# A change to a kernel

A Trainium2 kernel in Tile. Each change is traced through the code before it is run; then its result is given, and at the end why.

## The inputs

From the reference program:

~~~python
D_MODEL = 1024
BATCH = 1
SEQ = 128
DEPTH = 2
DEC_BATCH = 1
DEC_SEQ = 512
PAST_LEN = 128
GRID_W = 64
ROPE_BASE = 10000.0
EPS = 1e-6
NEG_INF = -1e30
Q_BLOCK = 128
N_BRANCH = 4
BRANCH_W = 256
A_HEADS = 4
A_KV_HEADS = 2
A_GROUP = A_HEADS // A_KV_HEADS
A_HD = 64
A_WINDOW = 128
A_SCALE = A_HD ** -0.5
B_HEADS = 4
B_Q_RANK = 192
B_KV_RANK = 128
B_NOPE = 64
B_ROPE = 32
B_VD = 64
B_SCALE = (B_NOPE + B_ROPE) ** -0.5
C_GROUPS = 4
C_GW = 64
C_WINDOWS = (2, 4, 8, 16)
D_HEADS = 4
D_DK = 64
D_DV = 64
D_CONV = 5
D_CHUNK = 64
FF_RAW = -(-8 * D_MODEL // 3)
D_FF = -(-FF_RAW // 256) * 256
IN_SIZES = (A_HEADS * A_HD, A_KV_HEADS * A_HD, A_KV_HEADS * A_HD,
            B_Q_RANK, B_KV_RANK, B_ROPE,
            C_GROUPS * C_GW,
            D_HEADS * (2 * D_DK + D_DV), D_HEADS * D_DV, 2 * D_HEADS, 2 * D_HEADS,
            N_BRANCH * D_MODEL)
P_IN = sum(IN_SIZES)
kernel_name = 'hybrid_prefix_diffusion_step'
~~~

The reference program's inputs, by name, type and shape:

~~~text
x_prompt: float32 [1, 128, 1024]
x_sample: float32 [1, 512, 1024]
cache_a_k: float32 [1, 2, 128, 2, 64]
cache_a_v: float32 [1, 2, 128, 2, 64]
cache_b_ckv: float32 [1, 2, 128, 128]
cache_b_krope: float32 [1, 2, 128, 32]
state_d_fwd: float32 [1, 2, 4, 64, 64]
state_d_bwd: float32 [1, 2, 4, 64, 64]
c: float32 [1, 1024]
c_ctx: float32 [1024]
w_mod: float32 [2, 1024, 6144]
b_mod: float32 [2, 6144]
g_pre1: float32 [2, 1024]
g_post1: float32 [2, 1024]
g_pre2: float32 [2, 1024]
g_post2: float32 [2, 1024]
w_in: float32 [2, 1024, 6256]
a_sink: float32 [2, 4]
b_g_cq: float32 [2, 192]
b_g_ckv: float32 [2, 128]
b_w_uq: float32 [2, 192, 384]
b_w_ukv: float32 [2, 128, 512]
c_w_pool: float32 [2, 4, 64, 64]
c_scale: float32 [2, 256]
d_conv: float32 [2, 5, 768]
d_a_log: float32 [2, 2, 4]
d_dt_bias: float32 [2, 2, 4]
d_g_norm: float32 [2, 64]
w_br: float32 [2, 4, 256, 1024]
w_o: float32 [2, 1024, 1024]
w_up: float32 [2, 1024, 5632]
w_down: float32 [2, 2816, 1024]
~~~

## The kernel

This version passes the check below. Parts that the changes do not touch are left out, as marked.

~~~python
from itertools import chain
import numpy as np
import concourse.bass as bass
import concourse.tile as tile
from concourse import mybir
F32 = mybir.dt.float32
F32R = mybir.dt.float32r
I32 = mybir.dt.int32
AF = mybir.ActivationFunctionType
ALU = mybir.AluOpType
AX = mybir.AxisListType
PSUM = mybir.MemoryType.PSUM if hasattr(mybir, "MemoryType") else bass.MemoryType.PSUM
D = 1024
KT = 8
NS = 512
NTOK = 640
NT = 5
DEPTH = 2
HV = ((0, 320), (320, 320))
D_FF = 2816
FT = D_FF // 128
FGROUPS = ((0, 8), (8, 15), (15, 22))
BQ, BKV = 192, 128
EPS = 1e-6
A_SC = 64 ** -0.5
B_SC = 96 ** -0.5
C_AQ, C_AK, C_TM, C_CIN, C_QKV, C_Z, C_AB, C_GATE = 0, 256, 384, 864, 1120, 1888, 2144, 2160
NEG = -1e30
BLK = 32
MSTR = 129 * 128
SLOT = 1280
TG = 648
PRI = 4000
BG = 3
CONV_POOL = ()
O_ID, O_LE, O_GE = 0, 128, 256
O_LVL = 384
O_ONE = O_LVL + 128
CW = O_ONE + 128
O_GT, O_LT = CW, CW + 128
O_AM = CW + 256
O_PA, O_PB = O_AM + 256, O_AM + 384
CALL = O_PB + 32
RS_S1 = -2.0 ** (-1 / 3)
RS_S0 = -(3 / 8 * 2.0 ** (-1 / 3)) ** 0.2
RS_F = RS_S0 ** 2, RS_S1 ** 2
RS_SEED = 1597463007.0 - 2.0 ** 31 + float(np.log2(-RS_S0)) * 2.0 ** 23
def host_constants():
# ... lines 49 to 72 left out
    for dim, o in ((64, 0), (32, 2)):
# ... lines 74 to 78 left out
        if dim == 64:
            rope[:, 0], rope[:, 1] = np.tile(cs, (2, 1)), np.tile(sn, (2, 1))
# ... lines 81 to 87 left out
            rc[(gi % 2) * 64:(gi % 2) * 64 + 64, gi // 2, o:o + T] = (np.float32(1) / (hi - lo).astype(np.float32))
    return c, rope, rc
def bc(ap, axis, n):
    a = ap.unsqueeze(axis)
    shape = list(a.shape)
    shape[axis] = n
    return a.to_broadcast(shape)
class Step:
    def __init__(self, nc, tc, pools, I, O):
        self.nc, self.tc, self.I, self.O = nc, tc, I, O
        self.sb, self.psp, self.dr = pools
        self.n = 0
        self.dma = nc.sync
        self.bg = None
    def name(self, s):
        self.n += 1
        return f"{s}_{self.n}"
    BUFS = dict(raw=2, whi=3, wlo=3, acc=4, tg=2, cv=2, oh=4, X=2, T=2, U=4, V=2, P=2, dt=2, st=4)
    PSB = dict(g=3, s=2, c=1, t=1, o=1)
    def t(self, tag, shape, dt=F32, bufs=None):
        n = self.name(tag)
        return self.sb.tile(list(shape), dt, name=n, tag=tag, bufs=bufs or self.BUFS.get(tag, 1))
    def ps(self, tag):
        return self.psp.tile([128, 512], F32, name=self.name("ps" + tag), tag="ps" + tag, bufs=self.PSB[tag])
    def mm(self, out, lhsT, rhs, start=True, stop=True):
        self.nc.tensor.matmul(out, lhsT, rhs, start=start, stop=stop, skip_group_check=True)
    def tr(self, out, in_):
        k = in_.shape[0]
        base = in_.base_partition() if hasattr(in_, "base_partition") else 0
        self.nc.tensor.transpose(out, in_, self.ident[base:base + k, base:base + k])
    def wchunk(self, parts, a, b, tags=("whi", "wlo")):
        nc = self.nc
        raw = self.t("raw", [128, 1024])
        rv = raw[:, :a * b].rearrange("p (a b) -> p a b", b=b)
        for sl, src in parts:
            self.dma.dma_start(rv[:, :, sl], src)
        hi, lo = (self.t(t, [128, 1024 if t[0] == "w" else SLOT], F32R)[:, :a * b] for t in tags)
        nc.scalar.activation(hi, raw[:, :a * b], AF.Copy)
        nc.vector.tensor_tensor(lo, raw[:, :a * b], hi, op=ALU.subtract)
        return hi.rearrange("p (a b) -> p a b", b=b), lo.rearrange("p (a b) -> p a b", b=b)
    def wchunk1(self, src):
        nc = self.nc
        raw = self.t("raw", [128, 1024])[:, :512]
        self.dma.dma_start(raw, src.rearrange("p k c -> p (k c)"))
        w = self.t("oh", [128, SLOT], F32R)[:, :1024].rearrange("p (a c) -> p a c", a=2)
        nc.scalar.activation(w[:, 0, :], raw, AF.Copy)
        nc.vector.tensor_tensor(w[:, 1, :], raw, w[:, 0, :], op=ALU.subtract)
        return w[:, 0:1, :], w[:, 1:2, :]
    def split(self, hi, lo, src, scale=None):
        nc = self.nc
        if scale is None:
            nc.scalar.activation(hi, src, AF.Copy)
            nc.vector.tensor_tensor(lo, src, hi, op=ALU.subtract)
        else:
            nc.scalar.activation(hi, src, AF.Copy, scale=scale)
            nc.vector.scalar_tensor_tensor(lo, src, scale, hi, op0=ALU.mult, op1=ALU.subtract)
    def fm(self, outs, w, h, nk, halves=(0, 1)):
        (whi, wlo), (hhi, hlo) = w, h
        for hf in halves:
            out, (o, sz) = outs[hf], HV[hf]
            for k in range(nk):
                for y, (wt, ht) in enumerate(((whi, hhi), (whi, hlo), (wlo, hhi))):
                    self.mm(out, wt(k), ht(k)[:, o:o + sz], k == 0 and y == 0, k == nk - 1 and y == 2)
    def fm_h(self, wch, hh, bank="g", outs=None, halves=(0, 1)):
        whi, wlo = wch
        if outs is None:
            outs = [self.ps(bank)[:, :320] for _ in HV]
        self.fm(outs, (lambda k: whi[:, k, :], lambda k: wlo[:, k, :]),
                (lambda k: hh[0][:, k, :], lambda k: hh[1][:, k, :]), KT, halves)
        return outs
    def tmm(self, out, w, kws, hs, khs, tok, first, last):
        whi, wlo = w
        hhi, hlo = hs
        n = len(kws)
        for x, (kw, kh) in enumerate(zip(kws, khs)):
            a, b = hhi(kh)[:, tok * 128:tok * 128 + 128], hlo(kh)[:, tok * 128:tok * 128 + 128]
            for y, (l, r) in enumerate(((a, whi[:, kw, :]), (a, wlo[:, kw, :]), (b, whi[:, kw, :]))):
                self.mm(out, l, r, first and x == 0 and y == 0, last and x == n - 1 and y == 2)
    def follow(self, ins, prev):
        self.tc.add_manual_dep(ins.ins, prev.ins.name,
                               mybir.DependencyInfo(mybir.DependencyClass.Sync, mybir.DependencyReason.DATA),
                               reason="order")
    def rsqrt(self, dst, ss, scale, eps=EPS):
        nc = self.nc
        sh = list(dst.shape)
# ... lines 173 to 175 left out
        def square():
            if sh[1:] == [1]:
                nc.vector.tensor_scalar(u, y, y, v, op0=ALU.mult, op1=ALU.mult)
            else:
                nc.vector.tensor_tensor(u, y, y, op=ALU.mult)
                nc.vector.tensor_tensor(u, u, v, op=ALU.mult)
        nc.vector.tensor_scalar(v, ss, scale, eps, op0=ALU.mult, op1=ALU.add)
        nc.vector.tensor_scalar(y.bitcast(I32), v.bitcast(I32), -0.5, RS_SEED, op0=ALU.mult, op1=ALU.add)
        square()
# ... lines 185 to 203 left out
    def mod_begin(self, l):
        I = self.I
        M = dict(l=l, ga=self.dr.tile([2, 2, 1024], F32, name=self.name("ga")))
        M["gp"] = self.t("gp", [128, 2, KT], bufs=2)
        for w, n in enumerate(("g_pre1", "g_pre2")):
            self.dma.dma_start(M["gp"][:, w, :], I[n][l].rearrange("(k p) -> p k", p=128))
        M["A"] = self.t("modA", [128, 2, 2, KT], bufs=2)
        M["B"] = self.t("modB", [128, 2, 2, KT], bufs=2)
        return M
    def mod_bias(self, l, g):
        row = self.t("cv", [128, TG])[:, :512]
        for j in range(4):
            self.dma.dma_start(row[32 * j:32 * j + 32, :],
                               self.I["b_mod"][l, g * 2048 + j * 512:g * 2048 + j * 512 + 512].partition_broadcast(32))
        return row
    def mod_group(self, M, g, bank, tr_tag, tags=("raw",)):
        nc, I, l = self.nc, self.I, M["l"]
        pb = self.ps(bank)
        row = self.mod_bias(l, g) if g == 0 else None
        n = 0
        for k in range(KT):
            for hf in range(2):
                tg = tags[n % len(tags)]
                n += 1
                raw = self.t(tg, [128, 1024 if tg == "raw" else SLOT])[:, :1024]
# ... lines 229 to 237 left out
        yield
    def mod_group_v(self, M, g, bank, tr_tag):
        nc, I, l = self.nc, self.I, M["l"]
        pb = self.ps(bank)
        for j in range(4):
            acc = self.t("P", [128, SLOT])[:, :1024].rearrange("p (s c) -> p s c", s=2)
# ... lines 244 to 260 left out
    def mod_finish(self, M, g, pb, row, tr_tag):
# ... lines 262 to 268 left out
        for kind, which, j0 in ops:
# ... lines 270 to 278 left out
        if g:
# ... lines 280 to 286 left out
            for jj in range(2):
                self.dma.dma_start(M["ga"][g - 1, :, jj * 512:jj * 512 + 512], gr[32 * (j0 + jj):32 * (j0 + jj) + 2, :])
    def prenorm(self, i, x, M, which, hh):
        nc = self.nc
        s = 0 if i < 4 else 1
        xn = self.t("P", [128, SLOT])[:, :1024]
        ss = self.t("ss", [128, 1], bufs=4)
        r = self.t("rr", [128, 1], bufs=4)
        nc.scalar.activation(xn, x, AF.Square, accum_out=ss)
        self.rsqrt(r, ss, 1.0 / D)
        nc.scalar.activation(xn, x, AF.Copy, scale=r)
        tps = [self.ps("t"), self.ps("c")]
        h32 = xn.rearrange("p (k t) -> p k t", k=KT)
        for k in range(KT):
            self.tr(tps[k // 4][:, (k % 4) * 128:(k % 4) * 128 + 128], h32[:, k, :])
        sl = slice(i * 128, i * 128 + 128)
        for q in range(2):
            for k in range(4 * q, 4 * q + 4):
                a, b = M["A"][:, which, s, k:k + 1], M["B"][:, which, s, k:k + 1]
                tp = tps[q][:, (k % 4) * 128:(k % 4) * 128 + 128]
                if k % 2:
                    nc.scalar.activation(h32[:, k, :], tp, AF.Identity, bias=b, scale=a)
                else:
                    nc.vector.tensor_scalar(h32[:, k, :], tp, a, b, op0=ALU.mult, op1=ALU.add)
            ks = slice(4 * q, 4 * q + 4)
            nc.scalar.activation(hh[0][:, ks, sl], h32[:, ks], AF.Copy)
            eng = nc.gpsimd if q == 0 else nc.vector
            eng.tensor_tensor(hh[1][:, ks, sl], h32[:, ks], hh[0][:, ks, sl], op=ALU.subtract)
    def first_norm(self, x_in, hh, mod, M):
        nc = self.nc
        xt = [self.t("X", [128, 2 * SLOT]).rearrange("p (k t) -> p k t", k=4) for _ in range(2)]
        for i in range(NT):
            x = self.x_load(x_in, i)
            xn = self.t("P", [128, SLOT])[:, :1024]
            ss = self.t("ss", [128, 1], bufs=4)
            r = self.t("rr", [128, 1], bufs=4)
            nc.scalar.activation(xn, x, AF.Square, accum_out=ss)
            self.rsqrt(r, ss, 1.0 / D)
            nc.scalar.activation(xn, x, AF.Copy, scale=r)
            tps = [self.ps("t"), self.ps("c")]
            for k in range(KT):
                self.tr(tps[k // 4][:, (k % 4) * 128:(k % 4) * 128 + 128], xn[:, k * 128:k * 128 + 128])
            for q, cp in enumerate((nc.scalar.copy, nc.vector.tensor_copy)):
                cp(xt[q][:, :, i * 128:i * 128 + 128], tps[q].rearrange("p (k t) -> p k t", k=4))
            for _ in range(3):
                next(mod, None)
        for _ in mod:
            pass
        pre = [self.tm_chunk(0, c) for c in range(2)]
        for k in range(KT):
            v = xt[k // 4][:, k % 4, :]
# ... lines 338 to 342 left out
            eng.tensor_tensor(hh[1][:, k, :], v, hh[0][:, k, :], op=ALU.subtract)
        return pre
    def new_h(self):
        return self.t("hhi", [128, KT, NTOK], F32R), self.t("hlo", [128, KT, NTOK], F32R)
    def load_G(self, M, which):
        out = []
        for s in range(2):
            g = self.t("oh", [128, SLOT])[:, :1024]
            self.dma.dma_start(g, M["ga"][which, s].partition_broadcast(128))
            out.append(g)
        return out
    def layer_consts(self, l):
        nc, I, dma = self.nc, self.I, self.dma
        L = {}
# ... lines 357 to 381 left out
        L["taps"] = taps
        return L
    def w_in(self, l, c0, n):
        return self.I["w_in"][l][:, c0:c0 + n].rearrange("(k p) c -> p k c", p=128)
    def tm_chunk(self, l, c):
        ks = slice(2 * c, 2 * c + 2)
        return self.wchunk([(slice(0, 480), self.w_in(l, C_TM, 480)[:, ks, :]),
                            (slice(480, 496), self.w_in(l, C_AB, 16)[:, ks, :])], 2, 496)
    def proj_tm(self, l, hh, pre):
        tmx = self.t("X", [128, 2 * SLOT])
        hs = (lambda k: hh[0][:, k, :], lambda k: hh[1][:, k, :])
        ps = [self.ps(t) for t in "gggss"]
        for c in range(4):
            ch = pre[c] if c < len(pre) else self.tm_chunk(l, c)
            for i in range(NT):
                self.tmm(ps[i][:, :496], ch, (0, 1), hs, (2 * c, 2 * c + 1), i, c == 0, c == 3)
        out = []
        for i in range(NT):
            t = tmx[:, i * 496:i * 496 + 496]
            self.nc.scalar.copy(t, ps[i][:, :496])
            out.append(t)
        ab = tmx[:, :NT * 496].rearrange("p (i c) -> p i c", c=496)[:, :, 480:496]
        return out, ab
    def fm_tile(self, l, hh, c0):
        ch = self.wchunk([(slice(0, 128), self.w_in(l, c0, 128))], KT, 128)
        r = self.fm_h(ch, hh)
        if self.bg:
            for _ in range(BG):
                next(self.bg, None)
        return r
    def mixer_c(self, l, hh, L):
        nc = self.nc
        W = 680
        rc = self.t("V", [128, SLOT])[:, :1280].rearrange("p (a t) -> p a t", a=2)
        self.dma.dma_start(rc, self.I["rcnt"])
        hi = self.t("oh", [128, SLOT], F32R)[:, :1280].rearrange("p (a t) -> p a t", a=2)
        lo = self.t("oh", [128, SLOT], F32R)[:, :1280].rearrange("p (a t) -> p a t", a=2)
        for a in range(2):
            ps = self.fm_tile(l, hh, C_CIN + a * 128)
            x = self.t("T", [128, SLOT])
            wp = x[:, 704:832]
            nc.gpsimd.memset(wp, 0.0)
            for g in range(2):
                self.dma.dma_start(wp[64 * g:64 * g + 64, 64 * g:64 * g + 64], self.I["c_w_pool"][l, 2 * a + g])
            for s, n in ((0, 8), (520, 16), (664, 16)):
                nc.gpsimd.memset(x[:, s:s + n], 0.0)
            nc.scalar.copy(x[:, 8:328], ps[0])
            nc.scalar.copy(x[:, 328:520], ps[1][:, :192])
            nc.scalar.copy(x[:, 536:664], ps[1][:, 192:320])
            r = self.t("P", [128, SLOT])
            nc.vector.memset(r[:, 664:680], 0.0)
            n1 = 679
            nc.vector.tensor_tensor(r[:, :n1], x[:, :n1], x[:, 1:n1 + 1], op=ALU.add)
            if a == 0:
                steps = ((64, 128, 2),)
            else:
                steps = ((0, 128, 2), (0, 128, 4), (64, 128, 8))
            for p0, p1, d in steps:
                n1 = 680 - 2 * d
                nc.vector.tensor_tensor(r[p0:p1, :n1], r[p0:p1, :n1], r[p0:p1, d:n1 + d], op=ALU.add)
            y = self.t("P", [128, SLOT])
            for g in range(2):
                w = (2, 4, 8, 16)[2 * a + g]
                sl = slice(64 * g, 64 * g + 64)
                for o, b, n in ((0, 8, NS), (NS, 536, 128)):
                    nc.vector.tensor_tensor(y[sl, o:o + n], r[sl, b - w // 2:b - w // 2 + n], rc[sl, a, o:o + n], op=ALU.mult)
            for o, b, n in ((0, 8, NS), (NS, 536, 128)):
                nc.vector.tensor_tensor(y[:, o:o + n], y[:, o:o + n], x[:, b:b + n], op=ALU.subtract)
            for o, n in HV:
                p = self.ps("t")[:, :320]
                self.mm(p, wp, y[:, o:o + n])
                nc.scalar.activation(hi[:, a, o:o + n], p, AF.Copy, scale=L["csc"][:, a:a + 1])
                nc.vector.scalar_tensor_tensor(lo[:, a, o:o + n], p, L["csc"][:, a:a + 1], hi[:, a, o:o + n],
                                               op0=ALU.mult, op1=ALU.subtract)
        return hi, lo
    def mixer_a(self, l, hh, L, tm):
        nc, I, O = self.nc, self.I, self.O
        q = self.t("T", [128, SLOT]).rearrange("p (g t) -> p g t", g=2)
        sl1 = self.t("T", [128, SLOT])
        qr = sl1[:, :1024].rearrange("p (g t) -> p g t", g=2)
        ck, cvt = sl1[:, 1024:1152], sl1[:, 1152:1280]
        sl2 = self.t("U", [128, SLOT])
# ... lines 464 to 468 left out
        for g in range(2):
            ch = self.wchunk([(slice(0, 64), wq[:, :, g * 64:g * 64 + 64]),
                              (slice(64, 128), wq[:, :, 128 + g * 64:192 + g * 64])], KT, 128)
            ps = self.fm_h(ch, hh)
            for p, (o, n) in zip(ps, HV):
                nc.scalar.copy(q[:, g, o:o + n], p)
        ps = self.fm_tile(l, hh, C_AK)
        for p, (o, n) in zip(ps, HV):
            nc.scalar.copy(k[:, o:o + n], p)
        self.dma.dma_start(ckt, I["cache_a_k"][0, l].rearrange("t h d -> t (h d)"))
        self.dma.dma_start(cvt, I["cache_a_v"][0, l].rearrange("t h d -> t (h d)"))
# ... lines 480 to 497 left out
        for i in range(NT):
            if i < 4:
                kb = [j for j in (i - 1, i + 1, i) if 0 <= j < 4]
                nb = len(kb) + 1
            else:
                kb, nb = [4], 1
            W = nb * 128
            qs = slice(i * 128, i * 128 + 128)
            for h in range(4):
# ... lines 507 to 529 left out
                for c in range(nb):
                    self.tr(tp[:, c * 128:c * 128 + 128], pt[:, c * 128:c * 128 + 128])
                nc.scalar.copy(pT[:, :W], tp[:, :W])
                vs = slice(64 * (h // 2), 64 * (h // 2) + 64)
                if h % 2 == 0:
                    opv = self.ps("o")
                po = opv[64 * (h % 2):64 * (h % 2) + 64, 0:128]
                for c in range(nb):
                    v = cvt[:, vs] if (i < 4 and c == nb - 1) else tm[kb[c]][:, vs]
                    self.mm(po, v, pT[:, c * 128:c * 128 + 128], c == 0, c == nb - 1)
                if h % 2:
                    ov = opv[:, 0:128]
                    nc.scalar.copy(hi[:, h // 2, qs], ov)
                    self.a_done = nc.vector.tensor_tensor(lo[:, h // 2, qs], ov, hi[:, h // 2, qs], op=ALU.subtract)
        return hi, lo
    def mixer_b(self, l, L, tm):
        nc, I, O = self.nc, self.I, self.O
        ss = self.t("b_ss", [128, NT, 2])
        rr = self.t("b_rr", [128, NT, 2])
        for i in range(NT):
# ... lines 550 to 586 left out
        R = slice(64, 96)
# ... lines 588 to 602 left out
        def rope(dst, src):
            p = self.ps("t")
            self.mm(p[R, :], permB[R, :], src)
            tmp = self.t("dt", [128, 512])
            nc.vector.tensor_tensor(tmp[R, :NS], p[R, :], rpt[R, 1, :], op=ALU.mult)
            nc.gpsimd.tensor_tensor(dst, src, rpt[R, 0, :], op=ALU.mult)
            nc.vector.tensor_tensor(dst, dst, tmp[R, :NS], op=ALU.add)
# ... lines 610 to 618 left out
        for h in range(4):
# ... lines 620 to 630 left out
            for o, n in ((0, 512), (512, 256)):
                p = self.ps("s")
                self.mm(p[0:64, :n], wukv[:, h * 128:h * 128 + 64], ckvT[:, o:o + n])
                self.follow(nc.scalar.copy(kc[0:64, o:o + n], p[0:64, :n]), self.a_done)
            self.follow(nc.gpsimd.tensor_copy(kc[R, :], krc[R, :768]), self.a_done)
            ob, oc = 64 * (h % 2), h // 2
# ... lines 637 to 641 left out
            for i in range(NT):
# ... lines 643 to 667 left out
                for c in range(min(4, W // 128)):
                    self.tr(tp[:, c * 128:c * 128 + 128], pt[:, c * 128:c * 128 + 128])
                nc.scalar.copy(pT[:, :min(W, 512)], tp[:, :min(W, 512)])
                if W > 512:
                    self.tr(po[:, 128:256], pt[:, 512:640])
                    nc.vector.tensor_copy(pT[:, 512:640], po[:, 128:256])
                for c, j in enumerate(vl):
                    self.mm(po[o2, :128], vb[:, j, vs], pT[:, c * 128:c * 128 + 128], c == 0, c == len(vl) - 1)
                nc.scalar.copy(hi[o2, oc, qs], po[o2, :128])
                nc.vector.tensor_tensor(lo[o2, oc, qs], po[o2, :128], hi[o2, oc, qs], op=ALU.subtract)
        return hi, lo
    def gdn_scalars(self, L, ab):
        nc = self.nc
        G = {}
# ... lines 682 to 717 left out
            nc.scalar.activation(kg[:, :, d * 4:d * 4 + 4], pv[:, 2 + d], AF.Exp)
        nc.scalar.activation(el, pv[:, 4], AF.Exp)
        nc.vector.tensor_tensor(kg, kg, be, op=ALU.mult)
        return dict(be=be, g2=g2.bitcast(F32), eg=eg, kg=kg, el=el)
    def proj_d(self, l, hh, L):
        nc = self.nc
        for pr in range(2):
            for w in range(3):
                ps = self.fm_tile(l, hh, C_QKV + w * 256 + pr * 128)
                x = self.t("tg", [128, TG])
                for s, n in ((0, 2), (514, 2), (644, 4)):
                    nc.gpsimd.memset(x[:, s:s + n], 0.0)
                nc.scalar.copy(x[:, 2:322], ps[0])
                nc.scalar.copy(x[:, 322:514], ps[1][:, :192])
                nc.scalar.copy(x[:, 516:644], ps[1][:, 192:320])
                a = self.t("cv", [128, TG])
                tp = L["taps"][:, w * 2 + pr, :]
                eng = nc.gpsimd if w in CONV_POOL else nc.vector
                eng.tensor_scalar(a[:, :642], x[:, 0:642], tp[:, 0:1], None, op0=ALU.mult)
                for j in range(1, 5):
                    eng.scalar_tensor_tensor(a[:, :642], x[:, j:j + 642], tp[:, j:j + 1], a[:, :642], op0=ALU.mult, op1=ALU.add)
                nc.scalar.activation(x[:, 0:642], a[:, :642], AF.Tanh, scale=0.5)
                nc.vector.scalar_tensor_tensor(a[:, :642], x[:, 0:642], 1.0, a[:, :642], op0=ALU.add, op1=ALU.mult)
                self.dma.dma_start(self.xd[l, pr, w, :, 0:512], a[:, 0:512])
                self.dma.dma_start(self.xd[l, pr, w, :, 512:640], a[:, 514:642])
        for pr in range(2):
            ps = self.fm_tile(l, hh, C_Z + pr * 128)
            sz = self.t("tg", [128, TG])
            for p, (o, n) in zip(ps, HV):
                nc.scalar.activation(sz[:, o:o + n], p, AF.Tanh, scale=0.5)
                nc.vector.scalar_tensor_tensor(sz[:, o:o + n], sz[:, o:o + n], 1.0, p, op0=ALU.add, op1=ALU.mult)
            self.dma.dma_start(self.xd[l, pr, 3], sz[:, 0:640])
    def mixer_d(self, l, L, G, pr, hi, lo):
        nc, I, O = self.nc, self.I, self.O
        v4 = lambda t: t.rearrange("p i (h c) -> p i h c", h=2)
        qk = self.t("V", [128, SLOT]).rearrange("p (a i c) -> p a i c", a=2, c=128)
        vv = self.t("V", [128, SLOT])[:, :640].rearrange("p (i c) -> p i c", c=128)
        qh_, kh_ = qk[:, 0], qk[:, 1]
        for w, dst in enumerate((qh_, kh_, vv)):
# ... lines 757 to 764 left out
            if w < 2:
                sq = self.t("P", [128, SLOT])[:, :640].rearrange("p (i c) -> p i c", c=128)
                nc.scalar.activation(sq, dst, AF.Square)
                ss = self.t("d_ss", [128, 10], bufs=2)
                rr = self.t("d_rr", [128, 10], bufs=2)
                nc.vector.tensor_reduce(ss, sq.rearrange("p i (h c) -> p (i h) c", c=64), axis=AX.X, op=ALU.add)
                self.rsqrt(rr, ss, 0.25)
                nc.vector.tensor_scalar(rr, rr, 0.5 * 64 ** -0.5 if w == 0 else 0.5, None, op0=ALU.mult)
                xv = dst.rearrange("p i (h c) -> p (i h) c", c=64)
# ... lines 774 to 776 left out
        XT = Xm.rearrange("p d (i h) c -> p d h i c", h=2)
        aT = self.t("X", [128, 2 * SLOT]).rearrange("p (d h i c) -> p d h i c", d=2, h=2, c=128)
        for i in range(NT):
# ... lines 780 to 783 left out
            eD, mb, kq = w[:, 0:512], w[:, 512:1024], w[:, 1024:1280]
            nc.scalar.copy(kq, p[:, :256])
            dp = self.ps("o")
            for d in range(2):
# ... lines 788 to 808 left out
        U, tmp = (x.rearrange("p (r c) -> p r c", c=BLK) for x in (pb, pt))
        blocks = lambda z: (z.rearrange("(b q) -> b q", q=BLK * 129)[:, :BLK * 128]
                            .rearrange("b (r c) -> b r c", c=128)[:, :, 0:BLK])
        P = slice(0, 40), slice(64, 104)
# ... lines 813 to 840 left out
        for d in range(2):
            tt = self.t("TU"[d], [128, SLOT])
            TT = tt.rearrange("p (m c) -> p m c", c=128)
            T = self.t("TU"[d], [128, SLOT]).rearrange("p (m c) -> p m c", c=128)
# ... lines 845 to 856 left out
                p = self.ps("to"[d])[:, :n * 128].rearrange("p (m c) -> p m c", c=128)
# ... lines 858 to 870 left out
                p = self.ps("to"[d])[:, :n * 64].rearrange("p (m c) -> p m c", c=64)
# ... lines 872 to 879 left out
            for i in range(NT):
# ... lines 881 to 885 left out
                self.tr(p[:, 256:384], kq[:, i, 128:256])
                nc.scalar.copy(uw[:, i, :], p[:, 0:256])
                nc.vector.tensor_copy(kq[:, i, 128:256], p[:, 256:384])
        seen = set()
        St = [None, None]
        H = slice(0, 64), slice(64, 128)
        for n in range(NT):
            for d in range(2):
# ... lines 894 to 901 left out
                S = St[d]
                pc = self.ps("c" if d == 0 else "o")
                vp = self.t("vp", [128, 128], bufs=2)
                if S is not None:
                    self.mm(pc[:, 0:128], uw[:, i, 128:256], S)
                    nc.vector.tensor_tensor(vp, uw[:, i, 0:128], pc[:, 0:128], op=ALU.subtract)
# ... lines 908 to 912 left out
                for h in range(2):
                    new = pc[H[h], 128 + 64 * h:192 + 64 * h]
                    if S is not None:
                        nc.vector.scalar_tensor_tensor(S2[H[h], H[h]], S[H[h], H[h]],
                                                       G["el"][H[h], i, d * 2 + pr:d * 2 + pr + 1], new,
                                                       op0=ALU.mult, op1=ALU.add)
                    else:
                        nc.vector.tensor_copy(S2[H[h], H[h]], new)
                if S is not None:
                    self.mm(pc[:, 256:384], kq[:, i, 128:256], S, True, False)
                for h in range(2):
                    self.mm(pc[:, 256 + 64 * h:320 + 64 * h], aT[:, d, h, i, :], vp[:, H[h]], S is None, True)
                if i not in seen:
                    nc.scalar.copy(ob[:, i, :], pc[:, 256:384])
                else:
                    nc.vector.tensor_tensor(ob[:, i, :], ob[:, i, :], pc[:, 256:384], op=ALU.add)
                seen.add(i)
                St[d] = S2
                if n == 0:
                    for h in range(2):
                        self.dma.dma_start(O["new_state_d_fwd" if d == 0 else "new_state_d_bwd"][0, l, 2 * pr + h],
                                           S2[H[h], H[h]])
        sz = self.t("cv", [128, TG])
        self.dma.dma_start(sz[:, 0:640], self.xd[l, pr, 3])
        sq = self.t("P", [128, SLOT])[:, :640]
        of = ob.rearrange("p i c -> p (i c)")
        nc.scalar.activation(sq, of, AF.Square)
        ss = self.t("o_ss", [128, 10], bufs=2)
        rr = self.t("o_rr", [128, 10], bufs=2)
        nc.vector.tensor_reduce(ss, sq.rearrange("p (n c) -> p n c", c=64), axis=AX.X, op=ALU.add)
        self.rsqrt(rr, ss, 1.0 / 64)
        ov = of.rearrange("p (n c) -> p n c", c=64)
        nc.vector.tensor_tensor(ov, ov, bc(rr, 2, 64), op=ALU.mult)
        p, p1 = self.ps("t"), self.ps("o")
        for i in range(NT):
            self.tr(p[:, i * 128:i * 128 + 128] if i < 4 else p1[:, 0:128], ob[:, i, :])
        nc.vector.scalar_tensor_tensor(sz[:, 0:512], p, L["gn"], sz[:, 0:512], op0=ALU.mult, op1=ALU.mult)
        nc.vector.scalar_tensor_tensor(sz[:, 512:640], p1[:, 0:128], L["gn"], sz[:, 512:640], op0=ALU.mult, op1=ALU.mult)
        self.split(hi[:, pr, :], lo[:, pr, :], sz[:, 0:640])
    def gate(self, l, hh, m, n):
        gp = self.fm_tile(l, hh, C_GATE + m * D + n * 128)
        tg = self.t("tg", [128, TG])[:, :NTOK]
        for p, (o, sz) in zip(gp, HV):
            self.nc.scalar.activation(tg[:, o:o + sz], p, AF.Tanh, scale=0.5)
        return tg
    def gates_ahead(self, l, hh, m):
        for n in range(KT):
            self.dma.dma_start(self.gd[l, n], self.gate(l, hh, m, n))
    def gates(self, l, hh, m, br, acc, first, mix, ahead=False):
        nc = self.nc
        wb = {}
        for n in range(KT):
            if n % 4 == 0:
                wb = self.wchunk([(slice(0, 512), self.I["w_br"][l, m][:, n * 128:n * 128 + 512]
                                   .rearrange("(k p) c -> p k c", p=128))], 2, 512)
            if ahead:
                tg = self.t("tg", [128, TG])[:, :NTOK]
                self.dma.dma_start(tg, self.gd[l, n])
            else:
                tg = self.gate(l, hh, m, n)
            bp = [self.ps("g")[:, :320] for _ in HV]
            cs = slice((n % 4) * 128, (n % 4) * 128 + 128)
            self.fm(bp, (lambda k: wb[0][:, k, cs], lambda k: wb[1][:, k, cs]),
                    (lambda k: br[0][:, k, :], lambda k: br[1][:, k, :]), 2)
            a = acc[n // 2][:, n % 2, :]
            for p, (o, sz) in zip(bp, HV):
                dst = a if first else tg
                nc.vector.scalar_tensor_tensor(dst[:, o:o + sz], tg[:, o:o + sz], 1.0, p, op0=ALU.add, op1=ALU.mult)
            if not first:
                nc.gpsimd.tensor_tensor(a, a, tg, op=ALU.add)
            if mix is not None:
                mh, ml = mix[n]
                self.split(mh, ml, a, 0.5)
    def x_load(self, src, i):
        x = self.t("V", [128, SLOT])[:, :1024]
        self.dma.dma_start(x, src(i))
        return x
    def out_proj(self, l, mix, M, xsrc, xdst, hh2):
        nc = self.nc
        G = self.load_G(M, 0)
        hs = (lambda k: mix[k][0], lambda k: mix[k][1])
        w = self.I["w_o"][l].rearrange("(k p) c -> p k c", p=128)
        ps = [self.ps(t) for t in "gggss"]
        for c in range(4):
            ch = self.wchunk([(slice(0, 512), w[:, 2 * c:2 * c + 2, 0:512])], 2, 512)
            for i in range(NT):
                self.tmm(ps[i], ch, (0, 1), hs, (2 * c, 2 * c + 1), i, c == 0, c == 3)
        t0, ss = [], []
        for i in range(NT):
            if i % 2 == 0:
                tt = self.t("acc", [128, SLOT])
            t = tt[:, (i % 2) * 512:(i % 2) * 512 + 512]
            nc.scalar.copy(t, ps[i])
            s = self.t("o_s2", [128, 2], bufs=6)
            j = self.t("tg", [128, TG])[:, :NTOK]
            nc.scalar.activation(j[:, :512], t, AF.Square, accum_out=s[:, 0:1])
            t0.append(t)
            ss.append(s)
        chs = [self.wchunk([(slice(0, 512), w[:, 2 * c:2 * c + 2, 512:1024])], 2, 512,
                           ("whi", "wlo") if c < 3 else ("oh", "oh")) for c in range(4)]
        for i in range(NT):
            p = self.ps("g")
            for c in range(4):
                self.tmm(p, chs[c], (0, 1), hs, (2 * c, 2 * c + 1), i, c == 0, c == 3)
            x = self.post(i, t0[i], p, ss[i], G, xsrc, xdst, M, 1, hh2)
        head = self.ffn_head(l, hh2)
        self.prenorm(4, x, M, 1, hh2)
        return head
    def post(self, i, t0, t1, s, G, xsrc, xdst, M, which, hh2):
        nc = self.nc
        x = self.x_load(xsrc, i)
        g = G[0 if i < 4 else 1]
        j = self.t("tg", [128, TG])[:, :NTOK]
        nc.scalar.activation(j[:, :512], t1, AF.Square, accum_out=s[:, 1:2])
        r = self.t("rr", [128, 1], bufs=4)
        sa = self.t("ss", [128, 1], bufs=4)
        nc.vector.tensor_tensor(sa, s[:, 0:1], s[:, 1:2], op=ALU.add)
        self.rsqrt(r, sa, 1.0 / D)
        nc.vector.scalar_tensor_tensor(t0, t0, r, g[:, 0:512], op0=ALU.mult, op1=ALU.mult)
        nc.vector.scalar_tensor_tensor(j[:, :512], t1, r, g[:, 512:1024], op0=ALU.mult, op1=ALU.mult)
        nc.gpsimd.tensor_tensor(x[:, 0:512], x[:, 0:512], t0, op=ALU.add)
        nc.vector.tensor_tensor(x[:, 512:1024], x[:, 512:1024], j[:, :512], op=ALU.add)
        self.dma.dma_start(xdst(i), x)
        if hh2 is not None and i < 4:
            self.prenorm(i, x, M, which, hh2)
        return x
    def up_chunk(self, l, c0):
        return self.wchunk([(slice(0, 128), self.I["w_up"][l][:, c0:c0 + 128].rearrange("(k p) c -> p k c", p=128))], KT, 128)
    def ffn_head(self, l, hh):
        head = {}
        for n, up in ((0, 0), (0, 1), (1, 0)):
            ch = self.up_chunk(l, up * D_FF + n * 128)
            p = self.ps("s" if up else "g")[:, :320]
            self.fm_h(ch, hh, outs=[p, None], halves=(0,))
            head[n, up] = ch, p
        return head
    def ffn(self, l, hh, head, M, Mn, xsrc, xdst, hh2, filler):
        step = lambda: next(filler, None) if filler is not None else None
        nc, I = self.nc, self.I
        wd = I["w_down"][l].rearrange("(k p) c -> p k c", p=128)
        ys = []
        G = None
        for gi, (f0, f1) in enumerate(FGROUPS):
            nf = f1 - f0
            parts = {}
            for nm in ("hi", "lo"):
                if nm == "hi":
                    tl = [self.t("X", [128, 2 * SLOT], F32R)[:, :2560].rearrange("p (a t) -> p a t", a=4) for _ in range(2)]
                else:
                    tl = [self.t(tg, [128, SLOT], F32R)[:, :1280].rearrange("p (a t) -> p a t", a=2)
                          for tg in ("T", "T", "U", "U")]
                per = 4 if nm == "hi" else 2
                parts[nm] = [tl[n // per][:, n % per, :] for n in range(nf)]
            for n in range(nf):
                gu = []
                for up in range(2):
                    bank = "s" if up else "g"
                    if gi == 0 and (n, up) in head:
                        ch, p = head[n, up]
                        outs = [p, self.ps(bank)[:, :320]]
                        self.fm_h(ch, hh, outs=outs, halves=(1,))
                    else:
                        outs = self.fm_h(self.up_chunk(l, up * D_FF + (f0 + n) * 128), hh, bank)
                    gu.append(outs)
                    step()
                gp, up = gu
                s = self.t("tg", [128, TG])[:, :NTOK]
                for p, (o, sz) in zip(gp, HV):
                    nc.scalar.activation(s[:, o:o + sz], p, AF.Silu)
                for p, (o, sz) in zip(up, HV):
                    nc.vector.tensor_tensor(s[:, o:o + sz], s[:, o:o + sz], p, op=ALU.mult)
                self.split(parts["hi"][n], parts["lo"][n], s)
            hs = (lambda k: parts["hi"][k], lambda k: parts["lo"][k])
            kc = [(k, min(k + 2, nf)) for k in range(0, nf, 2)]
            last = gi == len(FGROUPS) - 1
            for half in range(2):
                co = half * 512
                mk = lambda a, b: self.wchunk([(slice(0, 512), wd[:, f0 + a:f0 + b, co:co + 512])], b - a, 512)
                if gi == 0 and half == 0:
                    for i in range(NT):
                        if i < 4:
                            ys.append(self.t("acc", [128, SLOT])[:, :1024])
                        else:
                            ys.append(self.t("oh", [128, SLOT])[:, :1024])
                if last and half == 1:
                    G = self.load_G(M, 1)
                    chs = [mk(a, b) if b - a == 2 else self.wchunk1(wd[:, f0 + a:f0 + b, co:co + 512]) for a, b in kc]
                    for i in range(NT):
                        p = self.ps("g")
                        for ci, (a, b) in enumerate(kc):
                            self.tmm(p, chs[ci], range(b - a), hs, range(a, b), i, ci == 0, ci == len(kc) - 1)
                        y = ys[i]
                        nc.vector.tensor_tensor(y[:, 512:], y[:, 512:], p, op=ALU.add)
                        x = self.post(i, y[:, :512], y[:, 512:], self.ffs[i], G, xsrc, xdst, Mn, 0, hh2)
                    if hh2 is not None:
                        self.prenorm(4, x, Mn, 0, hh2)
                else:
                    ps = [self.ps(b) for b in ("ssctg" if half == 0 else "ggssc")]
                    for ci, (a, b) in enumerate(kc):
                        ch = mk(a, b)
                        step()
                        for i in range(NT):
                            self.tmm(ps[i], ch, range(b - a), hs, range(a, b), i, ci == 0, ci == len(kc) - 1)
                    for i in range(NT):
                        y = ys[i][:, co:co + 512]
                        if gi == 0:
                            nc.scalar.copy(y, ps[i])
                        else:
                            nc.vector.tensor_tensor(y, y, ps[i], op=ALU.add)
                    if last:
                        self.ffs = []
                        for i in range(NT):
                            s = self.t("o_s2", [128, 2], bufs=6)
                            j = self.t("tg", [128, TG])[:, :NTOK]
                            nc.scalar.activation(j[:, :512], ys[i][:, :512], AF.Square, accum_out=s[:, 0:1])
                            self.ffs.append(s)
    def run(self):
        nc, I, O, tc = self.nc, self.I, self.O, self.tc
# ... lines 1131 to 1137 left out
        xs = self.dr.tile([2, NTOK, D], F32, name="xs")
        n = 10 * MSTR
        self.z1 = [self.dr.tile([n], F32, name=f"z1_{d}") for d in range(2)]
        self.z2 = [[self.dr.tile([n], F32, name=f"z2_{d}_{w}") for w in range(2)] for d in range(2)]
        self.xd = self.dr.tile([DEPTH, 2, 4, 128, NTOK], F32, name="xd")
        self.gd = self.dr.tile([DEPTH, KT, 128, NTOK], F32, name="gd")
        M = self.mod_begin(0)
        mod0 = self.mod_group(M, 0, "o", "s", ("T", "U", "U"))
        def x_in(i):
            return I["x_sample"][0, i * 128:i * 128 + 128] if i < 4 else I["x_prompt"][0]
        def y_out(i):
            return O["y_sample"][0, i * 128:i * 128 + 128] if i < 4 else O["y_prompt"][0]
        def x_mid(w):
            return lambda i: xs[w, i * 128:i * 128 + 128]
        hh = self.new_h()
        pre = self.first_norm(x_in, hh, mod0, M)
        self.dma.dma_start(cst[:, O_LE:CW], I["cst"][:, O_LE:CW])
        raw = self.t("cv", [128, TG])[:, :256]
        self.dma.dma_start(raw, I["cst"][:, O_GT:O_GT + 256])
        tri = self.t("tri", [128, 256], F32R)
        nc.scalar.copy(tri, raw)
        self.tri = tri[:, 0:128], tri[:, 128:256]
        self.cGT, self.cLT = (x.bitcast(F32) for x in self.tri)
        zt = self.t("X", [128, 2 * SLOT])
        nc.gpsimd.memset(zt, 0.0)
        for d in range(2):
            for w in range(2):
                self.dma.dma_start(self.z2[d][w].rearrange("(p q) -> p q", p=128), zt[:, :n // 128])
        xsrc = x_in
        for l in range(DEPTH):
            tm, ab = self.proj_tm(l, hh, pre if l == 0 else [])
            L = self.layer_consts(l)
            G = self.gdn_scalars(L, ab)
# ... lines 1171 to 1195 left out
            hh = self.new_h()
            head = self.out_proj(l, mix, M, xsrc, x_mid(0), hh)
            Mn = None
            filler = None
            if l + 1 < DEPTH:
                Mn = self.mod_begin(l + 1)
                filler = chain(*(self.mod_group_v(Mn, g, "o", "t") for g in range(3)))
            nh = self.new_h() if l + 1 < DEPTH else None
            dst = x_mid(1) if l + 1 < DEPTH else y_out
            self.ffn(l, hh, head, M, Mn, x_mid(0), dst, nh, filler)
            xsrc, hh, M = x_mid(1), nh, Mn
_INS = ["x_prompt", "x_sample", "cache_a_k", "cache_a_v", "cache_b_ckv", "cache_b_krope", "state_d_fwd", "state_d_bwd",
# ... lines 1208 to 1210 left out
_OUTS = [("y_prompt", (1, 128, 1024)), ("y_sample", (1, 512, 1024)), ("new_cache_a_k", (1, 2, 128, 2, 64)),
# ... lines 1212 to 1214 left out
def kernel(**inputs):
# ... lines 1216 to 1223 left out
    for name, a in arrays.items():
        I[name[3:]] = nc.dram_tensor(name, a.shape, mybir.dt.from_np(a.dtype), kind="ExternalInput").ap()
    for name, shape in _OUTS:
        O[name] = nc.dram_tensor(f"out_{name}", shape, F32, kind="ExternalOutput").ap()
    with tile.TileContext(nc) as tc:
        with tc.tile_pool(name="sb", bufs=1) as sb, \
                tc.tile_pool(name="ps", bufs=1, space=bass.MemoryType.PSUM) as psp, \
                tc.tile_pool(name="dr", bufs=1, space=bass.MemoryType.DRAM) as dr:
# ... lines 1232 to 1235 left out
~~~

## The check

Each version is built for the chip and then run in the instruction-level simulator with its race detector on. The run must end, and the outputs must be finite and agree with the reference within bounds. A version can fail by a data race, a semaphore race, a deadlock, NaN or inf, wrong values, a read of memory that it has not written, or a refusal by the build. The simulator fills memory that was never written with NaN and refuses most reads of bytes that still belong to an earlier tile. Tile gives a tile its slot at its first write; tiles of one tag take their slots in the order in which the code first writes them, while other ready work may be reordered; a deadlock over slots is found when the kernel is built. The race detector takes semaphore waits and drains, with what follows from them, as order. Queue order serves between TensorE's matmuls and transposes, except in the row-tile case below; on another engine it does not order a compute instruction's write after an earlier compute instruction's read, whatever the distance. It also counts as data races, when nothing orders them, two engines on one PSUM bank and 32-partition quadrant, reads included; two matmuls from different row tiles of one tiling mode into one bank and quadrant; and two Pool instructions in which different Q7 cores both read or both write the same 16 partitions, the cores being counted from each operand's start partition. A wait on an engine's compute instruction covers its earlier compute instructions. Most reads of SBUF or PSUM bytes last written under another tensor's name are refused, padding included.

## Change 1, to the kernel above

~~~diff
--- before.py
+++ after.py
@@ -16,7 +16,7 @@
 NTOK = 640
 NT = 5
 DEPTH = 2
-HV = ((0, 320), (320, 320))
+HV = ((0, 384), (384, 256))
 D_FF = 2816
 FT = D_FF // 128
 FGROUPS = ((0, 8), (8, 15), (15, 22))
@@ -97,6 +97,7 @@
         self.nc, self.tc, self.I, self.O = nc, tc, I, O
         self.sb, self.psp, self.dr = pools
         self.n = 0
+        self.late = []
         self.dma = nc.sync
         self.bg = None
     def name(self, s):
@@ -151,7 +152,7 @@
     def fm_h(self, wch, hh, bank="g", outs=None, halves=(0, 1)):
         whi, wlo = wch
         if outs is None:
-            outs = [self.ps(bank)[:, :320] for _ in HV]
+            outs = [self.ps(bank)[:, :n] for _, n in HV]
         self.fm(outs, (lambda k: whi[:, k, :], lambda k: wlo[:, k, :]),
                 (lambda k: hh[0][:, k, :], lambda k: hh[1][:, k, :]), KT, halves)
         return outs
@@ -391,10 +392,20 @@
         tmx = self.t("X", [128, 2 * SLOT])
         hs = (lambda k: hh[0][:, k, :], lambda k: hh[1][:, k, :])
         ps = [self.ps(t) for t in "gggss"]
-        for c in range(4):
-            ch = pre[c] if c < len(pre) else self.tm_chunk(l, c)
-            for i in range(NT):
-                self.tmm(ps[i][:, :496], ch, (0, 1), hs, (2 * c, 2 * c + 1), i, c == 0, c == 3)
+        chs = {}
+        def part(c, tiles):
+            if c not in chs:
+                chs[c] = pre[c] if c < len(pre) else self.tm_chunk(l, c)
+            for i in tiles:
+                self.tmm(ps[i][:, :496], chs[c], (0, 1), hs, (2 * c, 2 * c + 1), i, c == 0, c == 3)
+        for c in range(2):
+            part(c, range(3))
+            if self.late:
+                self.late.pop(0)()
+        for c in range(2):
+            part(c, range(3, NT))
+        for c in range(2, 4):
+            part(c, range(NT))
         out = []
         for i in range(NT):
             t = tmx[:, i * 496:i * 496 + 496]
@@ -425,9 +436,9 @@
                 self.dma.dma_start(wp[64 * g:64 * g + 64, 64 * g:64 * g + 64], self.I["c_w_pool"][l, 2 * a + g])
             for s, n in ((0, 8), (520, 16), (664, 16)):
                 nc.gpsimd.memset(x[:, s:s + n], 0.0)
-            nc.scalar.copy(x[:, 8:328], ps[0])
-            nc.scalar.copy(x[:, 328:520], ps[1][:, :192])
-            nc.scalar.copy(x[:, 536:664], ps[1][:, 192:320])
+            nc.scalar.copy(x[:, 8:392], ps[0])
+            nc.scalar.copy(x[:, 392:520], ps[1][:, :128])
+            nc.scalar.copy(x[:, 536:664], ps[1][:, 128:256])
             r = self.t("P", [128, SLOT])
             nc.vector.memset(r[:, 664:680], 0.0)
             n1 = 679
@@ -448,7 +459,7 @@
             for o, b, n in ((0, 8, NS), (NS, 536, 128)):
                 nc.vector.tensor_tensor(y[:, o:o + n], y[:, o:o + n], x[:, b:b + n], op=ALU.subtract)
             for o, n in HV:
-                p = self.ps("t")[:, :320]
+                p = self.ps("t")[:, :n]
                 self.mm(p, wp, y[:, o:o + n])
                 nc.scalar.activation(hi[:, a, o:o + n], p, AF.Copy, scale=L["csc"][:, a:a + 1])
                 nc.vector.scalar_tensor_tensor(lo[:, a, o:o + n], p, L["csc"][:, a:a + 1], hi[:, a, o:o + n],
@@ -727,9 +738,9 @@
                 x = self.t("tg", [128, TG])
                 for s, n in ((0, 2), (514, 2), (644, 4)):
                     nc.gpsimd.memset(x[:, s:s + n], 0.0)
-                nc.scalar.copy(x[:, 2:322], ps[0])
-                nc.scalar.copy(x[:, 322:514], ps[1][:, :192])
-                nc.scalar.copy(x[:, 516:644], ps[1][:, 192:320])
+                nc.scalar.copy(x[:, 2:386], ps[0])
+                nc.scalar.copy(x[:, 386:514], ps[1][:, :128])
+                nc.scalar.copy(x[:, 516:644], ps[1][:, 128:256])
                 a = self.t("cv", [128, TG])
                 tp = L["taps"][:, w * 2 + pr, :]
                 eng = nc.gpsimd if w in CONV_POOL else nc.vector
@@ -970,7 +981,7 @@
                 self.dma.dma_start(tg, self.gd[l, n])
             else:
                 tg = self.gate(l, hh, m, n)
-            bp = [self.ps("g")[:, :320] for _ in HV]
+            bp = [self.ps("g")[:, :sz] for _, sz in HV]
             cs = slice((n % 4) * 128, (n % 4) * 128 + 128)
             self.fm(bp, (lambda k: wb[0][:, k, cs], lambda k: wb[1][:, k, cs]),
                     (lambda k: br[0][:, k, :], lambda k: br[1][:, k, :]), 2)
@@ -1014,10 +1025,8 @@
             p = self.ps("g")
             for c in range(4):
                 self.tmm(p, chs[c], (0, 1), hs, (2 * c, 2 * c + 1), i, c == 0, c == 3)
-            x = self.post(i, t0[i], p, ss[i], G, xsrc, xdst, M, 1, hh2)
-        head = self.ffn_head(l, hh2)
-        self.prenorm(4, x, M, 1, hh2)
-        return head
+            self.post(i, t0[i], p, ss[i], G, xsrc, xdst, M, 1, hh2)
+        return self.ffn_head(l, hh2)
     def post(self, i, t0, t1, s, G, xsrc, xdst, M, which, hh2):
         nc = self.nc
         x = self.x_load(xsrc, i)
@@ -1033,18 +1042,23 @@
         nc.gpsimd.tensor_tensor(x[:, 0:512], x[:, 0:512], t0, op=ALU.add)
         nc.vector.tensor_tensor(x[:, 512:1024], x[:, 512:1024], j[:, :512], op=ALU.add)
         self.dma.dma_start(xdst(i), x)
-        if hh2 is not None and i < 4:
-            self.prenorm(i, x, M, which, hh2)
-        return x
+        if hh2 is not None:
+            norm = lambda: self.prenorm(i, x, M, which, hh2)
+            if i < 3:
+                norm()
+            else:
+                self.late.append(norm)
     def up_chunk(self, l, c0):
         return self.wchunk([(slice(0, 128), self.I["w_up"][l][:, c0:c0 + 128].rearrange("(k p) c -> p k c", p=128))], KT, 128)
     def ffn_head(self, l, hh):
         head = {}
         for n, up in ((0, 0), (0, 1), (1, 0)):
             ch = self.up_chunk(l, up * D_FF + n * 128)
-            p = self.ps("s" if up else "g")[:, :320]
+            p = self.ps("s" if up else "g")[:, :HV[0][1]]
             self.fm_h(ch, hh, outs=[p, None], halves=(0,))
             head[n, up] = ch, p
+            if self.late:
+                self.late.pop(0)()
         return head
     def ffn(self, l, hh, head, M, Mn, xsrc, xdst, hh2, filler):
         step = lambda: next(filler, None) if filler is not None else None
@@ -1069,7 +1083,7 @@
                     bank = "s" if up else "g"
                     if gi == 0 and (n, up) in head:
                         ch, p = head[n, up]
-                        outs = [p, self.ps(bank)[:, :320]]
+                        outs = [p, self.ps(bank)[:, :HV[1][1]]]
                         self.fm_h(ch, hh, outs=outs, halves=(1,))
                     else:
                         outs = self.fm_h(self.up_chunk(l, up * D_FF + (f0 + n) * 128), hh, bank)
@@ -1103,9 +1117,7 @@
                             self.tmm(p, chs[ci], range(b - a), hs, range(a, b), i, ci == 0, ci == len(kc) - 1)
                         y = ys[i]
                         nc.vector.tensor_tensor(y[:, 512:], y[:, 512:], p, op=ALU.add)
-                        x = self.post(i, y[:, :512], y[:, 512:], self.ffs[i], G, xsrc, xdst, Mn, 0, hh2)
-                    if hh2 is not None:
-                        self.prenorm(4, x, Mn, 0, hh2)
+                        self.post(i, y[:, :512], y[:, 512:], self.ffs[i], G, xsrc, xdst, Mn, 0, hh2)
                 else:
                     ps = [self.ps(b) for b in ("ssctg" if half == 0 else "ggssc")]
                     for ci, (a, b) in enumerate(kc):
~~~

### Trace

1. Hunks in order.
- `HV` goes from 320/320 to 384/256 tokens.
- `self.late = []` is a Python list of deferred norms.
- `fm_h` sizes its PSUM views by `n` from `HV`.
- `proj_tm` issues chunks 0 and 1 for tiles 0-2, pops `late` twice, issues chunks 0 and 1 for tiles 3-4, then chunks 2 and 3 for all five. It touches `whi`/`wlo`/`raw`, banks g,g,g,s,s, and t and c through `prenorm`.
- `mixer_c` and `proj_d` change their copy offsets; `mixer_c`'s pooling product and `gates`' `bp` change width.
- `out_proj` no longer calls `prenorm(4)` itself.
- `post` norms tiles 0-2 at once and appends tiles 3 and 4 to `late`.
- `ffn_head` uses `HV[0][1]` and pops `late`; `ffn` uses `HV[1][1]` and drops its final `prenorm(4)`.

2. Widths. 384 fp32 is 1536 bytes, inside a 2 KiB bank, and 256 is 1024. `fm` writes `out` from `ht(k)[:, o:o + sz]`: half 0 reads columns 0..383 into a 384-wide view, half 1 reads 384..639 into a 256-wide view. In `ffn_head`, `p` is 384 wide and only half 0 runs. In `ffn`, the second entry is 256 wide and only half 1 runs. Input and output widths agree in each call.

3. Do the `mixer_c` copies cover the layout? Sample tokens belong at 8..519 and prompt tokens at 536..663. The copies write 8..391 (384), 392..519 (`ps[1][:, :128]`, tokens 384..511) and 536..663 (`ps[1]` 128..255, tokens 512..639). The memsets cover 0..7, 520..535 and 664..679. There is no gap and no overlap.

4. `proj_d` puts samples at 2..513 and prompt at 516..643. The copies write 2..385, 386..513 and 516..643; the memsets write 0..1, 514..515 and 644..647. The conv reads up to 4+641=645. All of that is written.

5. Remaining `HV` users. `gate`, the z path, the q and k copies of `mixer_a`, the silu/multiply in `ffn` and the `gates` product all zip `(o, sz)` with the views, so they follow the new sizes. `mixer_c`'s pooling reads `y[:, o:o + n]` into `[:, :n]`. Left-out lines of `mixer_a`, `mixer_b` and `run` might hold a literal 320; they are not shown, and the printed projection consumers all follow `HV`.

6. Does the lambda in `post` capture the wrong tile? `norm` closes over `i`, `x`, `M`, `which`, `hh2`, which are locals of one call of `post`. Tiles 3 and 4 come from two calls with separate scopes, so each keeps its own `x` and `i`.

7. `out_proj` then `ffn_head`, first trip. After five `post` calls, `hh2` columns 0..383 are written by norms 0, 1, 2, and `late` holds [3, 4]. Trip (0,0) runs half 0 and reads 0..383, all written; the pop norms tile 3 into 384..511. Trip (0,1) reads 0..383, and the pop norms tile 4 into 512..639. Trip (1,0) finds `late` empty. `ffn` then runs `halves=(1,)` over 384..639, with both norms already issued. With the old 320 split, half 0 would also have fitted; with 384 it needs exactly three tiles.

8. `ffn` of layer 0 then `proj_tm` of layer 1. `post` appends 3 and 4 again, into `nh`. The loop body opens with `proj_tm(l, hh, ...)` where `hh` is `nh`. Part(0, 0..2) reads columns 0..383, then norm 3; part(1, 0..2), then norm 4. Part(0, 3..4) and part(1, 3..4) read 384..639 after both. Layer 0 has an empty `late`, its pops having been guarded, and `first_norm` precedes it. In layer 1's `ffn`, `hh2` is None and nothing is appended. No entry outlives its consumer.

9. Accumulation flags. For tile 3 the order is chunk 0 (`first` true at x=0,y=0), chunk 1, 2, 3 (`last` at the end). For tile 0 the order is the same. Every tile has its own bank from `"gggss"`, so the one start per bank clears no other group's bits, as the Trainium skill's PSUM page describes the zero region. The transposes of the deferred norms go to tags t and c, which are different banks. The interleaving therefore leaves the partial sums alone.

10. Weight slots. `whi` and `wlo` have 3. In layer 1, chunks 0 and 1 occupy two; chunk 2 takes the third. Chunk 3 needs chunk 0's slot, whose last reader, part(0, 3..4), is issued before the chunk 3 load. The `chs` dict keeps only Python references; release hangs on accessors. In layer 0, `pre` supplies chunks 0 and 1 and the count is the same. `raw` with 2 is read right away by the split.

11. Can slots for x deadlock? `x_load` uses tag V with 2. `x` of tile 3 and of tile 4 now both stay live. Post(4) takes the slot of tile 2, whose norm and store are already issued. No V is taken between post(4) and the pops: `ffn_head` takes raw, whi, wlo, g, s; `proj_tm` takes raw, whi, wlo, g, s. `tmx` (X) is written only after the pops. A fourth V user would wait on a norm already issued. `prenorm` takes P (2), ss and rr (4 each), all short-lived.

12. PSUM slots in the head. g: (0,0) half 0, (1,0) half 0, then (0,0) half 1 makes three. The next g, for (1,0) half 1, waits for the silu of n=0, issued before it. s: (0,1) halves 0 and 1 make two. t and c serve each norm in turn and are emptied by its activations. In layer 1's `proj_tm`, the three g banks wait for the adds and `post` reads of the last tiles, which the norms do not hold back.

13. The single `hhi`/`hlo` slot. `nh` is first written by norm 0 in the last `post` loop, after the last up-projection of that layer. Later norms write disjoint columns. If the dependency between part(0, 0..2) reads and norm 3's write were tracked coarsely it would only order forward, giving no cycle. `Mn["A"]` and `Mn["B"]` stay live, with 2 buffers each, and the next `mod_begin` comes after layer 1's `out_proj`.

14. Operand legality. The matmuls stay at N ≤ 512, copies read fp32 PSUM, and GpSimd touches only SBUF in `prenorm`. No tag or shape grows in SBUF. The removed return of `post` has no printed reader left.

15. Weighing. The riskiest new access is half 1 of `ffn` and part(0, 3..4) reading deferred columns. It is closed by the pops in `ffn_head` and in `proj_tm` before `part(c, range(3, NT))`. No fault was found; the remaining doubt lies in left-out lines that could assume 320. The forecast is that the version passes.

Verdict before the run: it passes the check (chance of passing: 88 in 100).

### Result

The version passed the check.

## Why change 1 passed

A near version read memory that it had not written, or went out of bounds:

~~~text
RuntimeError: Attempt to read data for sbuf tensor hhi_1264_7668 (id: 760) accessed memory that's potentially conflicting with
  - hhi_1132_6957 (line 110, 
~~~

From that version to this one:

~~~diff
--- before.py
+++ after.py
@@ -393,10 +393,18 @@
         hs = (lambda k: hh[0][:, k, :], lambda k: hh[1][:, k, :])
         ps = [self.ps(t) for t in "gggss"]
-        for c in range(4):
-            ch = pre[c] if c < len(pre) else self.tm_chunk(l, c)
-            for i in range(NT):
-                if i == 3 and self.late:
-                    self.late.pop(0)()
-                self.tmm(ps[i][:, :496], ch, (0, 1), hs, (2 * c, 2 * c + 1), i, c == 0, c == 3)
+        chs = {}
+        def part(c, tiles):
+            if c not in chs:
+                chs[c] = pre[c] if c < len(pre) else self.tm_chunk(l, c)
+            for i in tiles:
+                self.tmm(ps[i][:, :496], chs[c], (0, 1), hs, (2 * c, 2 * c + 1), i, c == 0, c == 3)
+        for c in range(2):
+            part(c, range(3))
+            if self.late:
+                self.late.pop(0)()
+        for c in range(2):
+            part(c, range(3, NT))
+        for c in range(2, 4):
+            part(c, range(NT))
         out = []
         for i in range(NT):
~~~

The easiest place to break is `proj_tm` of layer 1. `post` leaves the norms of tiles 3 and 4 in `late`, so columns 384..511 and 512..639 of the new `hhi`/`hlo` are still unwritten when `proj_tm` opens. Here `part(c, range(3))` reads only columns 0..383. Each of the two trips then pops one norm, and both are issued before `part(c, range(3, NT))` reads the rest.

The near version popped one norm per chunk at `if i == 3 and self.late:`. At c = 0 that issued norm 3 just before tile 3, and tile 4 followed at once. Its read of columns 512..639 came before norm 4, which was popped only at c = 1. The tag `hhi` has one buffer, so those columns still held the earlier tile's bytes. That fits the message, a read of `hhi_1264_7668` that conflicts with `hhi_1132_6957`. The message as printed does not name the instruction, so the matmul of tile 4 in chunk 0 is the likely reader.

The rule comes from the check: most reads of bytes that still belong to an earlier tile are refused. Tile can order a read after a write only if the write is issued first. In `ffn_head` the same holds: half 0 stops at column 384, and three trips offer three pops for two norms before `ffn` runs `halves=(1,)`.

On a chip. No chip run of this version is shown, and a pass in the simulator leaves that open.

The trace in hindsight. The forecast was right. Step 8 decided it, with step 7 for the feed-forward head.

Step 13 is false in "the next `mod_begin` comes after layer 1's `out_proj`": `if l + 1 < DEPTH` fails at l = 1, so the only calls are `mod_begin(0)` and the one for layer 1, issued in layer 0. The two buffers suffice all the more.

Step 12 is false in "emptied by its activations": the transposed tiles with even k are read by `nc.vector.tensor_scalar`, only those with odd k by the activation. It is false as well that `post` reads hold the g banks before layer 1's `proj_tm`: in `ffn` the bank `p` is read only by the add into `y[:, 512:]`, and `post` then reads `y` in SBUF.

Step 5 left open a literal 320 in hidden lines of `mixer_a`, `mixer_b` or `run`; the pass shows that none breaks the check. The pass also settles the slot questions of steps 10 to 12 for the build.

To carry over. When a producer is deferred into a list popped between consumer steps, list for each consumer which columns it reads and count the pops issued before it. With more than one producer deferred, one pop per outer trip is too late if the first trip already reads every tile.
